# A change to a kernel

A Trainium2 kernel in raw Bass. Each change is traced through the code before it is run; then its result is given, and at the end why.

## The inputs

From the reference program:

~~~python
D_MODEL = 2048
BATCH = 1
SEQ = 256
DEPTH = 1
HEAD_DIM = 64
MIX_WIDTH = D_MODEL
A_WIDTH = MIX_WIDTH // 2
B_WIDTH = MIX_WIDTH - A_WIDTH
A_HEADS = A_WIDTH // HEAD_DIM
B_Q_HEADS = B_WIDTH // HEAD_DIM
B_KV_HEADS = max(1, B_Q_HEADS // 8)
B_GROUP = B_Q_HEADS // B_KV_HEADS
KV_B_WIDTH = B_KV_HEADS * HEAD_DIM
QKV_WIDTH = 3 * A_WIDTH + B_WIDTH + 2 * KV_B_WIDTH
DILATED_PATTERNS = ((128, 1), (512, 4), (2048, 16))
SWA_WINDOW = 128
BLOCK = 128
D_FF = ((8 * D_MODEL // 3 + 255) // 256) * 256
PLE_DIM = 256
ALIBI_MAX_BIAS = 8.0
EPS = 1e-6
kernel_name = 'hybrid_dilated_swa_macaron_layer'
_drawn_inputs = setup_inputs
def setup_inputs(seed: int = 0) -> dict:
    key = jax.random.key(seed)
    keys = jax.random.split(key, 32)
    ctr = [0]
    def nk():
        ctr[0] += 1
        return keys[ctr[0] - 1]
    def w(shape, fan_in):
        return jax.random.normal(nk(), (DEPTH,) + shape, jnp.float32) * (fan_in ** -0.5)
    def gain(n):
        return 1.0 + 0.05 * jax.random.normal(nk(), (DEPTH, n), jnp.float32)
    def small(shape, scale):
        return scale * jax.random.normal(nk(), (DEPTH,) + shape, jnp.float32)
    return {
        'x': jax.random.normal(nk(), (BATCH, SEQ, D_MODEL), jnp.float32),
        'p': jax.random.normal(nk(), (DEPTH, BATCH, SEQ, PLE_DIM), jnp.float32),
        'g_ffn1_pre': gain(D_MODEL),
        'w_ffn1_gate': w((D_MODEL, D_FF), D_MODEL),
        'w_ffn1_up': w((D_MODEL, D_FF), D_MODEL),
        'w_ffn1_down': w((D_FF, D_MODEL), D_FF),
        'g_ffn1_post': gain(D_MODEL),
        'g_mix_pre': gain(D_MODEL),
        'w_qkv': w((D_MODEL, QKV_WIDTH), D_MODEL),
        'b_qkv': small((QKV_WIDTH,), 0.02),
        'attn_sinks': small((B_KV_HEADS, B_GROUP), 1.0),
        'g_out_a': gain(A_WIDTH),
        'g_out_b': gain(B_WIDTH),
        'w_o': w((MIX_WIDTH, D_MODEL), MIX_WIDTH),
        'b_o': small((D_MODEL,), 0.02),
        'g_mix_post': gain(D_MODEL),
        'g_ffn2_pre': gain(D_MODEL),
        'w_ffn2_gate': w((D_MODEL, D_FF), D_MODEL),
        'w_ffn2_up': w((D_MODEL, D_FF), D_MODEL),
        'w_ffn2_down': w((D_FF, D_MODEL), D_FF),
        'g_ffn2_post': gain(D_MODEL),
        'g_ple_pre': gain(D_MODEL),
        'w_ple_gate': w((D_MODEL, D_MODEL), D_MODEL),
        'w_ple_proj': w((PLE_DIM, D_MODEL), PLE_DIM),
        'g_ple_post': gain(D_MODEL),
    }
def setup_inputs(seed=0):
    import zlib
    import numpy as np
    out = dict(_drawn_inputs(seed))
    spreads = {}
    factors = {'g_out_b': 2.67,
     'b_o': 4.583,
     'g_ffn2_pre': 2.939,
     'g_ffn2_post': 4.181,
     'g_ple_pre': 17.917,
     'g_out_a': 3.781,
     'g_ple_post': 3.139}
    for name, (base, spread) in spreads.items():
        noise = np.random.default_rng([zlib.crc32(name.encode()), seed]).standard_normal(out[name].shape)
        drawn = base * np.exp(spread * noise) if base else spread * noise
        out[name] = jnp.asarray(drawn.astype(out[name].dtype))
    for name, factor in factors.items():
        out[name] = (out[name] * factor).astype(out[name].dtype)
    return out
~~~

## The kernel

This version passes the check below. Parts that the changes do not touch are left out, as marked.

~~~python
from contextlib import ExitStack
import concourse.bass as bass
from concourse import mybir
F32 = mybir.dt.float32
F32R = mybir.dt.float32r
BF16 = mybir.dt.bfloat16
I32 = mybir.dt.int32
ALU = mybir.AluOpType
ACT = mybir.ActivationFunctionType
AX = mybir.AxisListType
P = 128
NB = 512
RING = 4
CPS = 2
EPS = 1e-6
HD = 64
WARM_1, WARM_2 = 6, 6
BIG = 1e30
VW = HD + 2
def layer_program(nc, x, p, g_ffn1_pre, w_ffn1_gate, w_ffn1_up, w_ffn1_down, g_ffn1_post,
                  g_mix_pre, w_qkv, b_qkv, attn_sinks, g_out_a, g_out_b, w_o, b_o, g_mix_post,
                  g_ffn2_pre, w_ffn2_gate, w_ffn2_up, w_ffn2_down, g_ffn2_post,
                  g_ple_pre, w_ple_gate, w_ple_proj, g_ple_post, out):
    _, S, D = x.shape
    F = w_ffn1_gate.shape[2]
    QKV = w_qkv.shape[2]
    PLE = p.shape[3]
    AW = g_out_a.shape[1]
    AH = AW // HD
    BH = attn_sinks.shape[1] * attn_sinks.shape[2]
    KVH = attn_sinks.shape[1]
    H = AH + BH
    T = S // P
    KC = D // P
    FC = F // P
    NBD = D // NB
    FB = F // NB
    CB = NB // P
    KS, FS = KC // CPS, FC // CPS
    QB, TAIL = QKV // NB, QKV % NB
    PC = PLE // P
# ... lines 42 to 46 left out
    S_QKV = S_DOWN1 + NBD * FS
    S_WO = S_QKV + (QB + 1) * KS
    S_FFN2 = S_WO + NBD * KS
    S_DOWN2 = S_FFN2 + 2 * KS * FB
    S_PROJ = S_DOWN2 + NBD * FS
    S_GATE = S_PROJ + NBD
    S_END = S_GATE + NBD * KS
    QH = 3 * AW
    KB = QH + BH * HD
    VB = KB + KVH * HD
    ZK, ZQ, ZKB = AW, 2 * AW, 2 * AW + BH * HD
    ZW = ZKB + KVH * HD
    QKV_BLOCKS = [(QH, NB), (KB, TAIL), (QH + NB, NB)] + [(part * AW + half * NB, NB)
                                                          for half in range(AW // NB) for part in range(3)]
    assert len(QKV_BLOCKS) == QB + 1 and sum(w for _, w in QKV_BLOCKS) == QKV
    B_QKV = 2 * FB + NBD
    B_WO = B_QKV + QB + 1
    B_FFN2 = B_WO + NBD
    B_PROJ = B_FFN2 + 2 * FB + NBD
    B_GATE = B_PROJ + NBD
    BPB = CB // CPS
    XU = KC // CPS
    U_X1 = 0
    U_H1 = U_X1 + XU
    U_MIX = U_H1 + BPB * FB
    U_O = U_MIX + XU
    U_X2 = U_O + XU
    U_H2 = U_X2 + XU
    U_P = U_H2 + BPB * FB
    U_PLE = U_P + 1
    UW = NB // BPB
    O_UNITS = list(range(XU // 2, XU)) + list(range(XU // 2))
    X_UNITS = list(range(XU))
    J_IN1, J_POST1, J_MIX, J_OB, J_OA, J_POSTM, J_IN2, J_POST2, J_PLE, J_POSTP = range(10)
    NJOB = 10
    OBLK = AW // NB
    squares = [T * (OBLK if j in (J_OA, J_OB) else NBD) for j in range(NJOB)]
    Q = [sum(squares[:j]) for j in range(NJOB + 1)]
    R_MIX, R_O, R_X2, R_PLE, R_OUT = (XU * k for k in range(5))
    CREDIT = 2
    PAIRS_B, PAIRS = BH // 2, H // 2
    NSLOT = (QB + 1) * KS
    L_KEYS = 2 * KS
    L_HEAD = L_KEYS + 2
    L_COUNT = L_KEYS + 4 * 5 + 3
    G_TAIL = (NSLOT - L_HEAD) // 2
    G_VALS = BH + AH // 2
    assert L_HEAD + 2 * (G_TAIL - 1) + 1 == NSLOT - 1 and G_TAIL - G_VALS < 4
    def slot_width(n):
        return TAIL if isinstance(n, int) and S_QKV + KS <= n < S_QKV + 2 * KS else NB
    def rows(w):
        return w[0].rearrange("(c p) n -> p c n", p=P)
    with ExitStack() as ctx:
        where = [(nc.sbuf_base + 127) // 128 * 128]
        def sb(name, shape, dt=F32):
            size = 4 if dt != BF16 else 2
            for d in shape[1:]:
                size *= d
            t = nc.alloc_sbuf_tensor_at(name, shape, dt, offset=where[0])
            where[0] += (size + 31) // 32 * 32
            return t
        def sem(name):
            return ctx.enter_context(nc.semaphore(name))
        raw = sb("raw", [P, RING, CPS, NB])
        w_high = sb("w_high", [P, RING, CPS, NB], F32R)
        w_rest = sb("w_rest", [P, RING, CPS, NB], F32R)
        x_high = sb("x_high", [P, KC, S], F32R)
        x_rest = sb("x_rest", [P, KC, S], F32R)
        resid = sb("resid", [P, T, D])
        branch = sb("branch", [P, T, D])
        silu_g = branch[:, 0, 0:T * NB].rearrange("p (t n) -> p t n", t=T)
        hidden = branch[:, 1, 0:T * NB].rearrange("p (t n) -> p t n", t=T)
        gain_row = sb("gain_row", [P, 2, NB])
        ident = sb("ident", [P, P])
        NG = 5
        G_FFN1, G_MIX, G_O, G_FFN2, G_PLE = (KC * k for k in range(NG))
        gain_T = sb("gain_T", [P, NG * KC])
        junk = sb("junk", [P, 2, NB], BF16)
        stat = sb("stat", [P, NJOB, T, NBD])
        ssum = sb("ssum", [P, NJOB, T])
        msq = sb("msq", [P, NJOB, T])
        rstd = sb("rstd", [P, NJOB, T])
        minus_half = sb("minus_half", [P, T])
        sinks = sb("sinks", [P, BH])
        spare = sb("spare", [P, 4])
        turns_from = where[0]
        h_high = sb("h_high", [P, FC, S], F32R)
        h_rest = sb("h_rest", [P, FC, S], F32R)
        turns_to = where[0]
        assert turns_to <= nc.sbuf_usable_end
        where[0] = turns_from
        z = sb("z", [P, T, ZW])
        bias_row = sb("bias_row", [P, QKV])
        vals = sb("vals", [P, T, AH + KVH, VW])
        k_swap = sb("k_swap", [P, T, KVH * HD])
        kb_T = sb("kb_T", [P, 2, S])
        qk_T = sb("qk_T", [P, 2, 2, S])
        dist_i = sb("dist_i", [P, 3 * P], I32)
# ... lines 145 to 150 left out
        score = sb("score", [P, 2, 3 * P])
        prob = sb("prob", [P, 2, 3 * P])
        PTR = 4
        prob_T = sb("prob_T", [P, PTR, 3 * P])
        peak = sb("peak", [P, 2, T])
        neg_peak = sb("neg_peak", [P, 2, T])
        neg_sinks = sb("neg_sinks", [P, BH])
        sink_e = sb("sink_e", [P, BH, T])
        denom = sb("denom", [P, 2 * T])
        assert where[0] <= turns_to
        where[0] = turns_from
        p_sb = sb("p_sb", [P, T, PLE])
        assert where[0] <= turns_from + CPS * S * 4
        p_high = sb("p_high", [P, PC, S], F32R)
        p_rest = sb("p_rest", [P, PC, S], F32R)
        emb = sb("emb", [P, T, D])
        ple_row = sb("ple_row", [P, D])
        sig = sb("sig", [P, T, NB])
        gated = sb("gated", [P, T, NB])
        assert where[0] <= turns_to
        where[0] = turns_from
        gain_in = sb("gain_in", [(NG - 1) * KC, P])
        gain1_in = sb("gain1_in", [KC, P])
        bank = [ctx.enter_context(nc.psum_tensor(f"bank{i}", [P, NB], F32)) for i in range(8)]
        acc = [bank[0:2], bank[2:4]]
        turn = bank[4:8]
        w_landed = [sem(f"w_landed{k}") for k in range(RING)]
        w_high_done, w_rest_done, w_used = sem("w_high_done"), sem("w_rest_done"), sem("w_used")
        x_landed = [sem(f"x_landed{k}") for k in range(XU)]
        gain1_landed, gains_landed = sem("gain1_landed"), sem("gains_landed")
        sinks_landed, p_landed = sem("sinks_landed"), sem("p_landed")
        row_landed = [sem("row_landed0"), sem("row_landed1")]
        bias_landed, mix_rows_landed = sem("bias_landed"), sem("mix_rows_landed")
        ple_row_landed, out_landed = sem("ple_row_landed"), sem("out_landed")
        pool_step, dve_step = sem("pool_step"), sem("dve_step")
        ident_ready, dist_ready = sem("ident_ready"), sem("dist_ready")
        gain_turned, gain_T_ready = sem("gain_turned"), sem("gain_T_ready")
        resid_ready = sem("resid_ready")
        turned = sem("turned")
        turn_high = sem("turn_high")
        turn_rest = sem("turn_rest")
        silu_ready, hidden_ready = sem("silu_ready"), sem("hidden_ready")
        squared, summed, rstd_ready = sem("squared"), sem("summed"), sem("rstd_ready")
# ... lines 194 to 202 left out
        def wait_prob_T(eng, h):
            if h < BH:
                eng.wait_ge(prob_T_b, h + 1)
            else:
                eng.wait_ge(prob_T_a, h - BH + 1)
        pair_bank, o_bank = bank[6], bank[7]
        def score_bank(g):
            return bank[0] if g > G_TAIL and (g - G_TAIL) % 2 else bank[4]
        def prob_bank(g):
            return bank[1] if g > G_TAIL and (g - G_TAIL) % 2 else bank[5]
        def blocks_for_pair(pr):
            if pr < PAIRS_B:
                return 2 if pr < PAIRS_B // 2 else 3
            return 5 if pr < (PAIRS_B + PAIRS) // 2 else 8
        def blocks_for_values(h):
            if h < BH:
                return 2
            return 6 if h < G_VALS else 9
        block = ctx.enter_context(nc.Block())
        @block.sync
        def _(sp):
            def load(n, k, src):
                if not (isinstance(n, int) and n < RING):
                    sp.wait_ge(w_rest_done, n - (RING - 1))
                sp.dma_start(raw[:, k, :, 0:src.shape[2]], src).then_inc(w_landed[k], 16)
            def load_block(n, w, slots, col, k0=0, s0=0, width=NB):
                v = rows(w)
                for s in range(s0, slots):
                    load(n + s, (k0 + s) % RING, v[:, CPS * s:CPS * s + CPS, bass.ds(col, width)])
            def ffn(n0, wg, wu, s0=0):
                load_block(n0, wg, KS, 0, s0=s0)
                load_block(n0 + KS, wu, KS, 0)
                with sp.Fori(1, FB) as i:
                    load_block(n0 + 2 * KS * i, wg, KS, NB * i)
                    load_block(n0 + KS + 2 * KS * i, wu, KS, NB * i)
            def down(n0, w, gain, blocks):
                with sp.Fori(0, NBD // 2) as j:
                    for h in range(2):
                        sp.wait_ge(branch_ready, CREDIT - 1 + blocks + 2 * j + h)
                        sp.dma_start(gain_row[:, h, :], gain[:, bass.ds(2 * NB * j + NB * h, NB)].to_broadcast([P, NB])
                                     ).then_inc(row_landed[h], 16)
                        load_block(n0 + FS * h + 2 * FS * j, w, FS, 2 * NB * j + NB * h, k0=FS * h)
            xv = x[0].rearrange("(t p) d -> p t d", p=P)
            for k in range(XU):
                sp.dma_start(resid[:, :, k * UW:(k + 1) * UW],
                             xv[:, :, k * UW:(k + 1) * UW]).then_inc(x_landed[k], 16)
                if k < RING or k % 2:
                    s = k if k < RING else RING + (k - RING) // 2
                    load(s, s % RING, rows(w_ffn1_gate)[:, CPS * s:CPS * s + CPS, 0:NB])
            ffn(S_FFN1, w_ffn1_gate, w_ffn1_up, RING + (XU - RING) // 2)
            down(S_DOWN1, w_ffn1_down, g_ffn1_post, 0)
            for i, (col, width) in enumerate(QKV_BLOCKS):
# ... lines 255 to 278 left out
            for nb in range(NBD):
                sp.wait_ge(resid_ready, R_OUT + BPB * (nb + 1))
                sp.dma_start(ov[:, :, nb * NB:(nb + 1) * NB],
                             resid[:, :, nb * NB:(nb + 1) * NB]).then_inc(out_landed, 16)
            sp.wait_ge(out_landed, 16 * NBD)
        @block.gpsimd
        def _(pool):
            steps = [0]
            def step(ins):
                steps[0] += 1
                ins.then_inc(pool_step, 1)
                pool.wait_ge(pool_step, steps[0])
            step(nc.gpsimd.memset(ident[:], 0.0))
            nc.gpsimd.affine_select(out=ident[:], in_=ident[:], compare_op=ALU.not_equal, fill=1.0,
                                    base=0, pattern=[[-1, P]], channel_multiplier=1).then_inc(ident_ready, 1)
            step(nc.gpsimd.memset(minus_half[:], -0.5))
            def factor(job):
                by = 4.0 if job in (J_POST1, J_POST2) else 1.0
                width = AW if job in (J_OA, J_OB) else D
                pool.wait_ge(summed, job + 1)
                step(nc.gpsimd.tensor_scalar(msq[:, job, :], ssum[:, job, :], by / width, by * EPS,
                                             ALU.mult, ALU.add))
                nc.gpsimd.tensor_tensor(rstd[:, job, :], msq[:, job, :], minus_half[:], ALU.pow
                                        ).then_inc(rstd_ready, 1)
            factor(J_IN1)
            factor(J_POST1)
            factor(J_MIX)
# ... lines 306 to 313 left out
            for job in (J_OB, J_OA, J_POSTM, J_IN2, J_POST2, J_PLE, J_POSTP):
                factor(job)
        @block.tensor
        def _(pe):
            def use_slot(n, k, high, rest, chunk, pair, first, last, width=NB):
                pe.wait_ge(w_rest_done, n + 1)
                for c in range(CPS):
                    for t in range(T):
                        o = pair[t][:, 0:width]
                        xh = high[:, chunk + c, t * P:(t + 1) * P]
                        xr = rest[:, chunk + c, t * P:(t + 1) * P]
                        nc.tensor.matmul(o, xh, w_high[:, k, c, 0:width], start=first and c == 0, stop=False)
                        nc.tensor.matmul(o, xh, w_rest[:, k, c, 0:width], start=False, stop=False)
                        ins = nc.tensor.matmul(o, xr, w_high[:, k, c, 0:width], start=False,
                                               stop=last and c == CPS - 1)
                ins.then_inc(w_used, 1)
            def turn_chunks(src, b):
                for c in range(CPS):
                    for t in range(T):
                        ins = nc.tensor.transpose(b[:, (c * T + t) * P:(c * T + t + 1) * P], src(t, c), ident[:])
                ins.then_inc(turned, 1)
            def turn_unit(src, u0, k, unit, sem_, need):
                pe.wait_ge(sem_, need)
                free = u0 + max(0, k - len(turn) + 1)
                if free:
                    pe.wait_ge(turn_rest, free)
                turn_chunks(lambda t, c: src(t, CPS * unit + c), turn[k % len(turn)])
            def lead_block(n0, b, u0, turn_k, units=X_UNITS, turned_before=0, width=NB):
                for k in range(turned_before, 2):
                    turn_k(k)
                for s in range(KS):
                    pe.wait_ge(turn_rest, u0 + s + 1)
                    use_slot(n0 + s, s % RING, x_high, x_rest, CPS * units[s], acc[b % 2], s == 0, s == KS - 1, width)
                    if s + 2 < KS and s + 2 >= turned_before:
                        turn_k(s + 2)
            def x_block(n0, b, units=X_UNITS, width=NB):
                for s in range(KS):
                    use_slot(n0 + s, s % RING, x_high, x_rest, CPS * units[s], acc[b % 2], s == 0, s == KS - 1, width)
            def resid_chunk(t, c):
                return resid[:, t, c * P:(c + 1) * P]
            def o_chunk(t, c):
                at = c * P if c < AW // P else ZQ + c * P - AW
                return z[:, t, at:at + P]
            def warm_up(times):
                for _ in range(times):
                    nc.tensor.matmul(bank[3][:, 0:P], ident[:], ident[:], start=True, stop=True)
            def turn_x(k):
                turn_unit(resid_chunk, U_X1, k, k, x_landed[k], 16)
                if k == 0:
                    pe.wait_ge(gain1_landed, 16)
                    nc.tensor.transpose(bank[2][:, 0:KC], gain1_in[:], ident[0:KC, 0:KC]).then_inc(gain_turned, 1)
                if k < 2:
                    warm_up(WARM_2)
            def turn_gains():
                pe.wait_ge(gains_landed, 16 * NG)
                pe.wait_ge(gain_T_ready, 1)
                n = (NG - 1) * KC
                nc.tensor.transpose(bank[2][:, 0:n], gain_in[0:n, :], ident[0:n, 0:n]).then_inc(gain_turned, 1)
            def ffn(n0, b0, u_x, u_h, f):
                even, odd = acc[b0 % 2], acc[(b0 + 1) % 2]
                def turn_hidden(i):
                    pe.wait_ge(hidden_ready, f * FB + i)
                    pe.wait_ge(turn_rest, u_h - BPB + BPB * i)
                    for j in range(BPB):
                        turn_chunks(lambda t, c: hidden[:, t, (CPS * j + c) * P:(CPS * j + c + 1) * P], turn[j])
                if f:
                    pe.wait_ge(biased, T * (NBD - 1))
                    lead_block(n0, b0, u_x, lambda k: turn_unit(resid_chunk, u_x, k, k, resid_ready, R_X2 + k + 1))
                    pe.wait_ge(biased, T * NBD)
                else:
                    lead_block(n0, b0, u_x, turn_x)
                    turn_gains()
                    pe.wait_ge(gain_T_ready, 2)
                x_block(n0 + KS, b0 + 1)
                with pe.Fori(1, FB) as i:
                    n = n0 + 2 * KS * i
                    pe.wait_ge(silu_ready, f * FB + i)
                    for s in range(KS):
                        use_slot(n + s, s % RING, x_high, x_rest, CPS * s, even, s == 0, s == KS - 1)
                        if s == 1:
                            turn_hidden(i)
                    pe.wait_ge(hidden_ready, f * FB + i)
                    for s in range(KS):
                        use_slot(n + KS + s, s % RING, x_high, x_rest, CPS * s, odd, s == 0, s == KS - 1)
                turn_hidden(FB)
            def down(n0, b0, u_h, f):
                pe.wait_ge(silu_ready, f * FB + FB)
                with pe.Fori(0, NBD // 2) as j:
                    for h in range(2):
                        pe.wait_ge(branch_ready, CREDIT - 1 + 2 * NBD * f + 2 * j + h)
                        for s in range(FS):
                            pe.wait_ge(turn_rest, u_h + s + 1)
                            use_slot(n0 + FS * h + s + 2 * FS * j, (FS * h + s) % RING, h_high, h_rest, CPS * s,
                                     acc[(b0 + h) % 2], s == 0, s == FS - 1)
            pe.wait_ge(ident_ready, 1)
            warm_up(WARM_1)
            ffn(S_FFN1, 0, U_X1, U_H1, 0)
            down(S_DOWN1, 2 * FB, U_H1, 0)
            def turn_shared_keys():
                pe.wait_ge(z_ready, 2)
                pe.wait_ge(swap_ready, 2 * T)
                pe.wait_ge(turn_rest, U_MIX + XU)
                for t in range(T):
                    nc.tensor.transpose(pair_bank[:, t * P:(t + 1) * P], z[:, t, ZKB:ZKB + P], ident[:])
                for t in range(T):
                    ins = nc.tensor.transpose(pair_bank[:, S + t * P:S + (t + 1) * P], k_swap[:, t, :], ident[:])
                ins.then_inc(pair_turned, 1)
            def turn_pair(pr):
# ... lines 422 to 426 left out
                for t in range(T):
                    ins = nc.tensor.transpose(pair_bank[:, t * P:(t + 1) * P], z[:, t, at:at + P], ident[:])
                if pr >= PAIRS_B:
                    for t in range(T):
                        ins = nc.tensor.transpose(pair_bank[:, S + t * P:S + (t + 1) * P],
                                                  z[:, t, ZK + at:ZK + at + P], ident[:])
                ins.then_inc(pair_turned, 1)
            def turn_count():
                pe.wait_ge(count_ready, 1)
                pe.wait_ge(pair_T_ready, 7)
                for c in range(3):
                    ins = nc.tensor.transpose(pair_bank[:, c * P:(c + 1) * P], count[:, c * P:(c + 1) * P], ident[:])
                ins.then_inc(count_turned, 1)
            def scores(g):
# ... lines 441 to 452 left out
                b = score_bank(g)
                nc.tensor.matmul(b[:, 0:S], q[:, P:S], k, start=True, stop=True)
                nc.tensor.matmul(b[:, S:S + P], q[:, 0:P], k[:, 0:P], start=True, stop=True).then_inc(scored, 1)
            def turn_prob(h):
                pe.wait_ge(prob_ready, h + 1)
                if h > G_TAIL:
                    if h > G_TAIL + 1:
                        wait_prob_T(pe, h - 2)
                elif h:
                    wait_prob_T(pe, h - 1)
                for c in range(3):
                    ins = nc.tensor.transpose(prob_bank(h)[:, c * P:(c + 1) * P],
                                              prob[:, h % 2, c * P:(c + 1) * P], ident[:])
                ins.then_inc(prob_turned, 1)
            def weigh(h):
                wait_prob_T(pe, h)
                pe.wait_ge(z_ready, blocks_for_values(h))
                pe.wait_ge(ones_ready, 1)
                if h % 2 == 0 and h:
                    pe.wait_ge(o_ready, h // 2)
                v = AH + h // (BH // KVH) if h < BH else h - BH
                w = prob_T[:, h % PTR, :]
                o = [o_bank[:, (h % 2 * T + t) * VW:(h % 2 * T + t + 1) * VW] for t in range(T)]
                nc.tensor.matmul(o[1], w[:, 0:P], vals[:, 0, v, :], start=True, stop=False)
                nc.tensor.matmul(o[1], w[:, P:2 * P], vals[:, 1, v, :], start=False, stop=True)
                nc.tensor.matmul(o[0], w[:, 2 * P:3 * P], vals[:, 0, v, :], start=True, stop=True
                                 ).then_inc(weighed, 1)
            def turn_mix(k):
                turn_unit(resid_chunk, U_MIX, k, k, resid_ready, R_MIX + k + 1)
            turn_mix(0)
            turn_mix(1)
            for L in range(NSLOT):
                i, s = divmod(L, KS)
                if i == 0:
                    pe.wait_ge(turn_rest, U_MIX + s + 1)
                if i >= 2 and s == 0:
                    pe.wait_ge(z_ready, i - 1)
                use_slot(S_QKV + L, s % RING, x_high, x_rest, CPS * s, acc[(B_QKV + i) % 2], s == 0, s == KS - 1,
                         QKV_BLOCKS[i][1])
                if L + 2 < XU:
                    turn_mix(L + 2)
                g = (L - L_HEAD) // 2
                if L == L_KEYS:
                    turn_shared_keys()
                elif L >= L_HEAD and L % 2 == 0:
                    if 0 < g <= G_VALS:
                        weigh(g - 1)
                    scores(g)
                elif L > L_KEYS:
                    if g >= 0:
                        turn_prob(g)
# ... lines 504 to 515 left out
            def turn_o(k):
                turn_unit(o_chunk, U_O, k, O_UNITS[k], resid_ready, R_O + k + 1)
            pe.wait_ge(o_ready, PAIRS)
            lead_block(S_WO, B_WO, U_O, turn_o, O_UNITS)
            for nb in range(1, NBD):
                if nb >= 2:
                    pe.wait_ge(biased, T * (nb - 1))
                x_block(S_WO + KS * nb, B_WO + nb, O_UNITS)
            ffn(S_FFN2, B_FFN2, U_X2, U_H2, 1)
            down(S_DOWN2, B_FFN2 + 2 * FB, U_H2, 1)
            def turn_ple(k):
                turn_unit(resid_chunk, U_PLE, k, k, resid_ready, R_PLE + k + 1)
            pe.wait_ge(p_landed, 16)
            pe.wait_ge(turn_rest, U_P)
            turn_chunks(lambda t, c: p_sb[:, t, c * P:(c + 1) * P], turn[len(turn) - 1])
            pe.wait_ge(turn_rest, U_PLE)
            for nb in range(NBD):
                if nb < 2:
# ... lines 534 to 541 left out
            for nb in range(1, NBD):
                if nb == 1:
                    pe.wait_ge(emb_ready, NBD)
                else:
                    pe.wait_ge(sig_ready, T * (nb - 1))
                x_block(S_GATE + KS * nb, B_GATE + nb)
        @block.scalar
        def _(act):
            def high(n, k):
                if isinstance(n, int) and n >= S_END:
                    return
                act.wait_ge(w_landed[k], 4 * n - 4 * k + 16)
                if not (isinstance(n, int) and n < RING):
                    act.wait_ge(w_used, n - (RING - 1))
                width = slot_width(n)
                nc.scalar.copy(w_high[:, k, :, 0:width], raw[:, k, :, 0:width]).then_inc(w_high_done, 1)
            def ahead(n, s0, count_, k0=0):
                for s in range(s0, s0 + count_):
                    high(n + s + RING, (k0 + s) % RING)
            def square(q, src, job, t, b):
                if not (isinstance(q, int) and q < 2):
                    act.wait_ge(squared, q - 1)
                nc.scalar.activation(junk[:, t % 2, :], src, ACT.Square, accum_out=stat[:, job, t, b]
                                     ).then_inc(squared, 1)
            def col(b):
                return slice(b, b + 1)
            def blk(b):
                return slice(b * NB, (b + 1) * NB)
            def x_unit(u0, k, unit, gain):
                act.wait_ge(turned, u0 + k + 1)
                for c in range(CPS):
                    ch = CPS * unit + c
                    ins = nc.scalar.activation(x_high[:, ch, :], turn[k % len(turn)][:, c * S:(c + 1) * S],
                                               ACT.Copy, scale=gain_T[:, gain + ch:gain + ch + 1])
                ins.then_inc(turn_high, 1)
            def square_resid(job, nb):
                for t in range(T):
                    square(Q[job] + T * nb + t, resid[:, t, blk(nb)], job, t, col(nb))
            def boundary(u0, gain, n0, job):
                act.wait_ge(gain_T_ready, 2)
                for k in range(XU):
                    x_unit(u0, k, k, gain)
                    if k >= RING:
                        high(n0 + k, k % RING)
                    if k % BPB == 1:
                        square_resid(job, k // BPB)
            def ffn(n0, b0, u_h, job):
                def silu(i):
                    act.wait_ge(w_used, n0 + KS + 2 * KS * i)
                    for t in range(T):
                        ins = nc.scalar.activation(silu_g[:, t, :], acc[b0 % 2][t][:], ACT.Silu,
                                                   scale=rstd[:, job, t:t + 1])
                    ins.then_inc(silu_ready, 1)
                def hidden_high(i):
                    for j in range(BPB):
                        act.wait_ge(turned, u_h - BPB + j + 1 + BPB * i)
                        nc.scalar.copy(h_high[:, bass.ds(CB * i - CB + CPS * j, CPS), :],
                                       turn[j][:].rearrange("p (c s) -> p c s", c=CPS)).then_inc(turn_high, 1)
                ahead(n0, KS - RING, RING - 1)
                act.wait_ge(rstd_ready, job + 1)
                silu(0)
                ahead(n0, KS - 1, KS + 1)
                with act.Fori(1, FB) as i:
                    n = n0 + 2 * KS * i
                    ahead(n, 0, 3)
                    hidden_high(i)
                    ahead(n, 3, KS - 4)
                    silu(i)
                    ahead(n, KS - 1, KS + 1)
                hidden_high(FB)
            def down(n0, b0, job):
                for nb in range(NBD):
                    n = n0 + FS * nb
                    ahead(n, 0, FS - 1, FS * nb)
                    act.wait_ge(w_used, n + FS)
                    for t in range(T):
                        square(Q[job] + T * nb + t, acc[(b0 + nb) % 2][t][:], job, t, col(nb))
                    ahead(n, FS - 1, 1, FS * nb)
            act.dma_start(gain1_in[:], g_ffn1_pre[0].rearrange("(c p) -> c p", p=P)).then_inc(gain1_landed, 16)
            act.wait_ge(ident_ready, 1)
            nc.scalar.activation(spare[:, 2:3], ident[:, 0:1], ACT.Silu)
            act.wait_ge(x_landed[0], 16)
            for n, g in enumerate((g_mix_pre, None, g_ffn2_pre, g_ple_pre)):
                for src, at in [(g_out_a, 0), (g_out_b, AW // P)] if g is None else [(g, 0)]:
                    v = src[0].rearrange("(c p) -> c p", p=P)
                    act.dma_start(gain_in[n * KC + at:n * KC + at + v.shape[0], :], v).then_inc(gains_landed, 16)
            act.dma_start(sinks[:], attn_sinks.rearrange("a k g -> a (k g)").to_broadcast([P, BH])
                          ).then_inc(sinks_landed, 16)
            act.wait_ge(gain_T_ready, 1)
            for k in range(XU):
                x_unit(U_X1, k, k, G_FFN1)
                high(k, k % RING)
                if k % BPB == 1:
                    square_resid(J_IN1, k // BPB)
            ffn(S_FFN1, 0, U_H1, J_IN1)
            down(S_DOWN1, 2 * FB, J_POST1)
            boundary(U_MIX, G_MIX, S_QKV, J_MIX)
            def pair_out(pr):
                act.wait_ge(pair_turned, pr + 2)
                if pr >= 2:
                    act.wait_ge(scored, 2 * pr - 2)
                n = 1 if pr < PAIRS_B else 2
                nc.scalar.copy(qk_T[:, pr % 2, 0:n, :], pair_bank[:, 0:n * S].rearrange("p (n s) -> p n s", n=n)
                               ).then_inc(pair_T_ready, 1)
            def exps(g):
                act.wait_ge(peak_ready, g + 1)
                if g >= 2:
                    act.wait_ge(prob_turned, g - 1)
                nc.scalar.activation(prob[:, g % 2, 0:S], score[:, g % 2, 0:S], ACT.Exp,
                                     bias=neg_peak[:, g % 2, 1:2], scale=HD ** -0.5)
                if g < BH:
                    nc.scalar.activation(sink_e[:, g, :], neg_peak[:, g % 2, :], ACT.Exp, bias=sinks[:, g:g + 1])
                nc.scalar.activation(prob[:, g % 2, S:S + P], score[:, g % 2, S:S + P], ACT.Exp,
                                     bias=neg_peak[:, g % 2, 0:1], scale=HD ** -0.5).then_inc(prob_ready, 1)
            def prob_T_out(h):
                act.wait_ge(prob_turned, h + 1)
                if h >= PTR:
                    act.wait_ge(weighed, h - PTR + 1)
                nc.scalar.copy(prob_T[:, h % PTR, :], prob_bank(h)[:, 0:3 * P]).then_inc(prob_T_b, 1)
            def square_o(job, b, t):
                at = (ZQ if job == J_OB else 0) + b * NB
                square(Q[job] + T * b + t, z[:, t, at:at + NB], job, t, col(b))
            act.wait_ge(sinks_landed, 16)
            for L in range(NSLOT):
                if L >= KS - RING:
                    high(S_QKV + L + RING, L % RING)
                g = (L - L_HEAD) // 2
                if L == L_KEYS:
# ... lines 670 to 691 left out
            for t in range(T):
                square_o(J_OA, 1, t)
            for k in range(XU):
                x_unit(U_O, k, O_UNITS[k], G_O)
                if k >= RING:
                    high(S_WO + k, k % RING)
            for nb in range(NBD):
                n = S_WO + KS * nb
                ahead(n, 0 if nb else KS - RING, KS - 1 if nb else RING - 1)
                for t in range(T):
                    act.wait_ge(biased, T * nb + t + 1)
                    square(Q[J_POSTM] + T * nb + t, branch[:, t, blk(nb)], J_POSTM, t, col(nb))
                ahead(n, KS - 1, 1)
            boundary(U_X2, G_FFN2, S_FFN2, J_IN2)
            ffn(S_FFN2, B_FFN2, U_H2, J_IN2)
            down(S_DOWN2, B_FFN2 + 2 * FB, J_POST2)
            act.wait_ge(turned, U_P + 1)
            nc.scalar.copy(p_high[:].rearrange("p c s -> p (c s)"), turn[len(turn) - 1][:]).then_inc(turn_high, 1)
            act.dma_start(ple_row[:], g_ple_post[:, :].to_broadcast([P, D])).then_inc(ple_row_landed, 16)
            for nb in range(NBD):
# ... lines 712 to 714 left out
                ins.then_inc(emb_ready, 1)
                high(S_GATE + nb, nb)
                if nb >= 2:
                    x_unit(U_PLE, nb - 2, nb - 2, G_PLE)
            for k in range(2, XU):
                x_unit(U_PLE, k, k, G_PLE)
                if k >= RING:
                    high(S_GATE + k, k % RING)
            for nb in range(NBD):
                square_resid(J_PLE, nb)
            for nb in range(NBD):
                n = S_GATE + KS * nb
# ... lines 727 to 740 left out
        def _(dve):
            steps = [0]
            def step(ins):
                steps[0] += 1
                ins.then_inc(dve_step, 1)
                dve.wait_ge(dve_step, steps[0])
            def rest(n, k):
                if isinstance(n, int) and n >= S_END:
                    return
                dve.wait_ge(w_high_done, n + 1)
                width = slot_width(n)
                nc.vector.tensor_tensor(w_rest[:, k, :, 0:width], raw[:, k, :, 0:width],
                                        w_high[:, k, :, 0:width].bitcast(F32), ALU.subtract).then_inc(w_rest_done, 1)
            def ahead(n, s0, count_, k0=0):
                for s in range(s0, s0 + count_):
                    rest(n + s + RING, (k0 + s) % RING)
            def blk(b):
                return slice(b * NB, (b + 1) * NB)
            def reduce(job):
                dve.wait_ge(squared, Q[job + 1])
                nc.vector.reduce_sum(ssum[:, job, :], stat[:, job, :, 0:squares[job] // T], axis=AX.X
                                     ).then_inc(summed, 1)
            def x_rest_unit(u0, k, unit, gain):
                dve.wait_ge(turn_high, u0 + k + 1)
                for c in range(CPS):
                    ch = CPS * unit + c
                    ins = nc.vector.scalar_tensor_tensor(
                        out=x_rest[:, ch, :], in0=turn[k % len(turn)][:, c * S:(c + 1) * S],
                        scalar=gain_T[:, gain + ch:gain + ch + 1], in1=x_high[:, ch, :].bitcast(F32),
                        op0=ALU.mult, op1=ALU.subtract)
                ins.then_inc(turn_rest, 1)
            def add_branch(job):
                def update(k):
                    at = slice(k * UW, (k + 1) * UW)
                    for t in range(T):
                        ins = nc.vector.scalar_tensor_tensor(out=resid[:, t, at], in0=branch[:, t, at],
                                                             scalar=rstd[:, job, t:t + 1], in1=resid[:, t, at],
                                                             op0=ALU.mult, op1=ALU.add)
                    ins.then_inc(resid_ready, 1)
                return update
            def boundary(u0, gain, n0, update):
                dve.wait_ge(gain_T_ready, 2)
                update(0)
                for k in range(XU):
                    if k + 1 < XU:
                        update(k + 1)
                    x_rest_unit(u0, k, k, gain)
                    if k >= RING:
                        rest(n0 + k, k % RING)
            def ffn(n0, b0, u_h, job, f):
                def gate_up(i):
                    dve.wait_ge(w_used, n0 + 2 * KS + 2 * KS * i)
                    dve.wait_ge(silu_ready, f * FB + 1 + i)
                    for t in range(T):
                        ins = nc.vector.scalar_tensor_tensor(out=hidden[:, t, :], in0=acc[(b0 + 1) % 2][t][:],
                                                             scalar=rstd[:, job, t:t + 1], in1=silu_g[:, t, :],
                                                             op0=ALU.mult, op1=ALU.mult)
                    ins.then_inc(hidden_ready, 1)
                def hidden_rest(i):
                    for j in range(BPB):
                        chunks = bass.ds(CB * i - CB + CPS * j, CPS)
                        dve.wait_ge(turn_high, u_h - BPB + j + 1 + BPB * i)
                        nc.vector.tensor_tensor(h_rest[:, chunks, :], turn[j][:].rearrange("p (c s) -> p c s", c=CPS),
                                                h_high[:, chunks, :].bitcast(F32), ALU.subtract).then_inc(turn_rest, 1)
                ahead(n0, KS - RING, KS + RING - 1)
                dve.wait_ge(rstd_ready, job + 1)
                gate_up(0)
                ahead(n0, 2 * KS - 1, 1)
                with dve.Fori(1, FB) as i:
                    n = n0 + 2 * KS * i
                    ahead(n, 0, 3)
                    hidden_rest(i)
                    ahead(n, 3, 2 * KS - 4)
                    gate_up(i)
                    ahead(n, 2 * KS - 1, 1)
                hidden_rest(FB)
            def down(n0, b0, job, f):
                for nb in range(NBD):
                    n = n0 + FS * nb
                    ahead(n, 0, FS - 1, FS * nb)
                    dve.wait_ge(row_landed[nb % 2], 16 * (2 * f + nb // 2 + 1))
                    for t in range(T):
                        if nb == NBD - 1 and t == T - 1:
                            reduce(job)
                        dve.wait_ge(squared, Q[job] + T * nb + t + 1)
                        ins = nc.vector.tensor_tensor(branch[:, t, blk(nb)], acc[(b0 + nb) % 2][t][:],
                                                      gain_row[:, nb % 2, :], ALU.mult)
                    ins.then_inc(branch_ready, 1)
                    ahead(n, FS - 1, 1, FS * nb)
                dve.wait_ge(branch_ready, CREDIT + (2 * f + 1) * NBD)
                dve.wait_ge(rstd_ready, job + 1)
            nc.vector.memset(spare[:, 0:1], 0.0).then_inc(branch_ready, CREDIT)
            dve.wait_ge(gain_turned, 1)
            nc.vector.tensor_copy(gain_T[:, 0:KC], bank[2][:, 0:KC]).then_inc(gain_T_ready, 1)
            dve.wait_ge(gain_T_ready, 1)
            for k in range(XU):
                x_rest_unit(U_X1, k, k, G_FFN1)
                rest(k, k % RING)
            dve.wait_ge(gain_turned, 2)
            nc.vector.tensor_copy(gain_T[:, KC:NG * KC], bank[2][:, 0:(NG - 1) * KC]).then_inc(gain_T_ready, 1)
            reduce(J_IN1)
            ffn(S_FFN1, 0, U_H1, J_IN1, 0)
            down(S_DOWN1, 2 * FB, J_POST1, 0)
            boundary(U_MIX, G_MIX, S_QKV, add_branch(J_POST1))
            reduce(J_MIX)
            def project_out(i):
                col, width = QKV_BLOCKS[i]
                dve.wait_ge(w_used, S_QKV + KS * (i + 1))
                if col < 2 * AW:
                    parts = [(0, width, col, None)]
                elif col < QH:
                    parts = [(0, width, None, (col - 2 * AW) // HD)]
                elif col < KB:
                    parts = [(0, width, ZQ + col - QH, None)]
                else:
                    parts = [(0, VB - KB, ZKB, None), (VB - KB, width, None, AH)]
                for at, to, dst, head in parts:
                    for t in range(T):
                        src, b = acc[(B_QKV + i) % 2][t][:, at:to], bias_row[:, col + at:col + to]
                        if head is None:
                            o = z[:, t, dst:dst + to - at]
                        else:
                            o = vals[:, t, head:head + (to - at) // HD, 0:HD]
                            src = src.rearrange("p (h d) -> p h d", d=HD)
                            b = b.rearrange("p (h d) -> p h d", d=HD)
                        ins = nc.vector.scalar_tensor_tensor(out=o, in0=src, scalar=rstd[:, J_MIX, t:t + 1], in1=b,
                                                             op0=ALU.mult, op1=ALU.add)
                ins.then_inc(z_ready, 1)
            def table_b():
                dve.wait_ge(dist_ready, 2)
                step(nc.vector.tensor_copy(dist[:], dist_i[:]))
                step(nc.vector.tensor_scalar(dist_b[:], dist[:], 0.0, BIG, ALU.is_lt, ALU.mult))
                step(nc.vector.tensor_scalar(count[:], dist[:], float(P), BIG, ALU.is_ge, ALU.mult))
                step(nc.vector.tensor_tensor(dist_b[:], dist_b[:], count[:], ALU.add))
                step(nc.vector.tensor_tensor(dist_b[:], dist_b[:], dist[:], ALU.add))
                dve.wait_ge(sinks_landed, 16)
                step(nc.vector.tensor_scalar(neg_sinks[:], sinks[:], -1.0, None, ALU.mult))
            def table_near():
                step(nc.vector.tensor_scalar(count[:], dist[:], float(P), None, ALU.is_le))
            def table_dilated(dil):
                step(nc.vector.tensor_scalar(bits[:], dist_i[:], dil - 1, None, ALU.bitwise_and))
                step(nc.vector.tensor_copy(dist_a[:], bits[:]))
                step(nc.vector.scalar_tensor_tensor(out=count[:], in0=dist_a[:], scalar=0.0, in1=count[:],
                                                    op0=ALU.is_equal, op1=ALU.add))
            def table_count():
                nc.vector.scalar_tensor_tensor(out=count[:], in0=dist[:], scalar=0.0, in1=count[:],
                                               op0=ALU.is_ge, op1=ALU.mult).then_inc(count_ready, 1)
                dve.wait_ge(count_ready, 1)
            def table_a():
                step(nc.vector.tensor_scalar(dist_a[:], count[:], 0.0, BIG, ALU.is_equal, ALU.mult))
                step(nc.vector.tensor_tensor(dist_a[:], dist_a[:], dist[:], ALU.add))
# ... lines 892 to 909 left out
            def prob_T_out(h):
                dve.wait_ge(prob_turned, h + 1)
                dve.wait_ge(weighed, h - PTR + 1)
                nc.vector.tensor_tensor(prob_T[:, h % PTR, :], prob_bank(h)[:, 0:3 * P], count_T[:], ALU.mult
                                        ).then_inc(prob_T_a, 1)
# ... lines 915 to 930 left out
            def scale_o(k):
                unit = O_UNITS[k]
                job = J_OA if unit < XU // 2 else J_OB
                at = unit * UW if unit < XU // 2 else ZQ - AW + unit * UW
                for t in range(T):
                    ins = nc.vector.tensor_scalar(z[:, t, at:at + UW], z[:, t, at:at + UW], rstd[:, job, t:t + 1],
                                                  None, ALU.mult)
                ins.then_inc(resid_ready, 1)
            for L in range(NSLOT):
# ... lines 940 to 967 left out
                if L == L_HEAD + 2 * BH + 6 + 2 * T * OBLK:
                    dve.wait_ge(rstd_ready, J_OB + 1)
                    dve.wait_ge(o_ready, PAIRS_B)
                    for k in range(XU // 2):
                        scale_o(k)
                if s == KS - 1:
# ... lines 974 to 998 left out
            def gain_mix(nb, last):
                for t in range(T):
                    if last and t == T - 1:
                        reduce(J_POSTM)
                    dve.wait_ge(squared, Q[J_POSTM] + T * nb + t + 1)
                    ins = nc.vector.tensor_tensor(branch[:, t, blk(nb)], branch[:, t, blk(nb)],
                                                  bias_row[:, D + nb * NB:D + (nb + 1) * NB], ALU.mult)
                ins.then_inc(branch_ready, 1)
# ... lines 1007 to 1027 left out
            nc.vector.tensor_tensor(p_rest[:].rearrange("p c s -> p (c s)"), turn[len(turn) - 1][:],
                                    p_high[:].rearrange("p c s -> p (c s)").bitcast(F32), ALU.subtract
                                    ).then_inc(turn_rest, 1)
            for k in range(XU):
                if k + 1 < XU:
# ... lines 1033 to 1060 left out
_OUT = (1, 256, 2048)
def kernel(**inputs):
# ... lines 1063 to 1067 left out
    for name, value in inputs.items():
        a = _np.ascontiguousarray(value)
        arrays[f"in_{name}"] = a
        args[name] = nc.dram_tensor(f"in_{name}", a.shape, mybir.dt.from_np(a.dtype), kind="ExternalInput").ap()
    out = nc.dram_tensor("out_h", _OUT, F32, kind="ExternalOutput").ap()
# ... lines 1073 to 1076 left out
~~~

## The check

Each version is built for the chip and then run in the instruction-level simulator with its race detector on. The run must end, and the outputs must be finite and agree with the reference within bounds. A version can fail by a data race, a semaphore race, a deadlock, NaN or inf, wrong values, a read of memory that it has not written, or a refusal by the build. The simulator fills memory that was never written with NaN and refuses most reads of bytes that still belong to an earlier tile. The race detector takes semaphore waits and drains, with what follows from them, as order. Queue order serves between TensorE's matmuls and transposes, except in the row-tile case below; on another engine it does not order a compute instruction's write after an earlier compute instruction's read, whatever the distance. It also counts as data races, when nothing orders them, two engines on one PSUM bank and 32-partition quadrant, reads included; two matmuls from different row tiles of one tiling mode into one bank and quadrant; and two Pool instructions in which different Q7 cores both read or both write the same 16 partitions, the cores being counted from each operand's start partition. A wait on an engine's compute instruction covers its earlier compute instructions. Most reads of SBUF or PSUM bytes last written under another tensor's name are refused, padding included.

## Change 1, to the kernel above

~~~diff
--- before.py
+++ after.py
@@ -366,9 +366,8 @@
                     warm_up(WARM_2)
             def turn_gains():
                 pe.wait_ge(gains_landed, 16 * NG)
-                pe.wait_ge(gain_T_ready, 1)
                 n = (NG - 1) * KC
-                nc.tensor.transpose(bank[2][:, 0:n], gain_in[0:n, :], ident[0:n, 0:n]).then_inc(gain_turned, 1)
+                nc.tensor.transpose(turn[3][:, 0:n], gain_in[0:n, :], ident[0:n, 0:n]).then_inc(gain_turned, 1)
             def ffn(n0, b0, u_x, u_h, f):
                 even, odd = acc[b0 % 2], acc[(b0 + 1) % 2]
                 def turn_hidden(i):
@@ -382,8 +381,7 @@
                     pe.wait_ge(biased, T * NBD)
                 else:
                     lead_block(n0, b0, u_x, turn_x)
-                    turn_gains()
-                    pe.wait_ge(gain_T_ready, 2)
+                    pe.wait_ge(gain_T_ready, 1)
                 x_block(n0 + KS, b0 + 1)
                 with pe.Fori(1, FB) as i:
                     n = n0 + 2 * KS * i
@@ -479,6 +477,7 @@
                                  ).then_inc(weighed, 1)
             def turn_mix(k):
                 turn_unit(resid_chunk, U_MIX, k, k, resid_ready, R_MIX + k + 1)
+            turn_gains()
             turn_mix(0)
             turn_mix(1)
             for L in range(NSLOT):
@@ -620,19 +619,18 @@
             act.dma_start(gain1_in[:], g_ffn1_pre[0].rearrange("(c p) -> c p", p=P)).then_inc(gain1_landed, 16)
             act.wait_ge(ident_ready, 1)
             nc.scalar.activation(spare[:, 2:3], ident[:, 0:1], ACT.Silu)
-            act.wait_ge(x_landed[0], 16)
+            act.wait_ge(gain_T_ready, 1)
+            for k in range(XU):
+                x_unit(U_X1, k, k, G_FFN1)
+                high(k, k % RING)
+                if k % BPB == 1:
+                    square_resid(J_IN1, k // BPB)
             for n, g in enumerate((g_mix_pre, None, g_ffn2_pre, g_ple_pre)):
                 for src, at in [(g_out_a, 0), (g_out_b, AW // P)] if g is None else [(g, 0)]:
                     v = src[0].rearrange("(c p) -> c p", p=P)
                     act.dma_start(gain_in[n * KC + at:n * KC + at + v.shape[0], :], v).then_inc(gains_landed, 16)
             act.dma_start(sinks[:], attn_sinks.rearrange("a k g -> a (k g)").to_broadcast([P, BH])
                           ).then_inc(sinks_landed, 16)
-            act.wait_ge(gain_T_ready, 1)
-            for k in range(XU):
-                x_unit(U_X1, k, k, G_FFN1)
-                high(k, k % RING)
-                if k % BPB == 1:
-                    square_resid(J_IN1, k // BPB)
             ffn(S_FFN1, 0, U_H1, J_IN1)
             down(S_DOWN1, 2 * FB, J_POST1)
             boundary(U_MIX, G_MIX, S_QKV, J_MIX)
@@ -836,11 +834,11 @@
             for k in range(XU):
                 x_rest_unit(U_X1, k, k, G_FFN1)
                 rest(k, k % RING)
-            dve.wait_ge(gain_turned, 2)
-            nc.vector.tensor_copy(gain_T[:, KC:NG * KC], bank[2][:, 0:(NG - 1) * KC]).then_inc(gain_T_ready, 1)
             reduce(J_IN1)
             ffn(S_FFN1, 0, U_H1, J_IN1, 0)
             down(S_DOWN1, 2 * FB, J_POST1, 0)
+            dve.wait_ge(gain_turned, 2)
+            nc.vector.tensor_copy(gain_T[:, KC:NG * KC], turn[3][:, 0:(NG - 1) * KC]).then_inc(gain_T_ready, 1)
             boundary(U_MIX, G_MIX, S_QKV, add_branch(J_POST1))
             reduce(J_MIX)
             def project_out(i):
~~~

### Trace

1. The diff, hunk by hunk.
 - `turn_gains`: drops `pe.wait_ge(gain_T_ready, 1)`; the output moves from `bank[2]` to `turn[3]`, which is bank 7.
 - PE `ffn`, f=0: drops the `turn_gains()` call; the `gain_T_ready` wait goes from 2 to 1.
 - PE: `turn_gains()` now stands before `turn_mix(0)`, after the first `down`.
 - ACT: drops the `x_landed[0]` wait; the five `gain_in` DMAs and the sinks DMA move behind the U_X1 loop.
 - DVE: the wait `gain_turned` 2 and the copy to `gain_T[:, KC:NG*KC]` move behind `down`, now reading `turn[3]`.

2. Sizes: D=2048, KC=16, S=256, T=2, XU=8, CB=4, BPB=2. D_FF=5632, so FC=44 and FB=11. U_X1=0, U_H1=8, U_MIX=8+22=30, NG=5.

3. Is `gains_landed` still reachable? The loop issues `g_mix_pre`, `g_out_a`, `g_out_b`, `g_ffn2_pre`, `g_ple_pre`: five DMAs, 80 in all, equal to `16 * NG`. No engine has to advance for them except ACT through the U_X1 loop, whose gate `gain_T_ready` 1 comes from DVE after the first gain transpose. PE meets `turn_gains` after `down`, and DVE meets `gain_turned` 2 after its own `down`. ACT `boundary` waits for `gain_T_ready` 2, which DVE gives before its boundary. The order has no cycle.

4. Does bank 2 stay ordered? `x_block(n0 + KS, 1)` writes `acc[1]`, banks 2 and 3. DVE's only read there now is the first gain copy, whose increment makes `gain_T_ready` 1, and PE waits for that value. Covered.

5. Is bank 7 free at `turn_gains`? In FFN1 the hidden turns use `turn[0]` and `turn[1]` only. The last earlier user of `turn[3]` is U_X1 unit k=7; DVE reads it and raises `turn_rest` to 8, ACT having read before through `turn_high`. PE in `down` has waited for `turn_rest` up to 30. Afterwards `turn_mix(3)` runs at L=1 behind `turn_rest` 32, which DVE raises after the gain copy in its own queue order, with completion covered by the wait on a later instruction. A 64-partition transpose input gives output [128, 64] in PSUM, and `turn[3][:, 0:64]` is a legal DVE source. Bank 7 holds up.

6. What lies under `gain_in`? After `turns_from = where[0]` the code allocates `h_high`, then resets `where[0] = turns_from` and allocates `gain_in`, [64, 128] fp32. So `gain_in` occupies bytes 0 to 511 of the region on partitions 0 to 63, and `gain1_in` bytes 512 to 1023. `h_high` starts at the same byte, on 128 partitions, 44·256·4 = 45056 bytes each.

7. Who writes `h_high`? In the first FFN trip, i=1, j=0, ACT waits `turned` ≥ 8−2+0+1+2 = 9 and copies into `h_high[:, bass.ds(0, 2), :]`, bytes 0 to 2047 of the region. That covers all of `gain_in`. Middle and last trips (i=6, chunks 20 to 23; i=11, chunks 40 to 43) lie above it.

8. Is that copy ordered after the `gain_in` DMAs? Before the change, PE waited for `gains_landed` 80 in `turn_gains` ahead of every hidden turn, so `turned` 9 carried the order. Now PE's path to `turned` 9 is: `lead_block`, `gain_T_ready` 1, `x_block`, `silu_ready`, `hidden_ready` 1, `turn_rest` 8. None of these follows from `gains_landed`. ACT itself waits on `rstd_ready`, `w_used`, `turned`, `w_landed`; the latter belong to SP's weight DMAs. The only `gains_landed` wait printed is in the later `turn_gains`. The Trainium skill's DMA page says only the full completion count means the data landed; issuing from ACT's own queue orders nothing. So the DMA writes and the ACT copy write the same bytes with no order, on every run: a write-write race. In time the DMAs would normally be long finished, but the detector takes semaphores.

9. What does `turn_gains` then read? PE has waited through `down` for the hidden units, so the `h_high` copy is ordered before it. The bytes of `gain_in` were last written under the name `h_high`, and the transpose would give FFN activations as gains. This comes after all of FFN1.

10. Remaining places. `gain1_in` is read by PE at k=0, ahead of `gain_turned` 1, so its overwrite is ordered. The sinks DMA is waited for by ACT and by DVE in `table_b` at `sinks_landed` 16, and `sinks` lies outside the shared region. Dropping `x_landed[0]` leaves ACT ordered to x data through `turned`; `square_resid(J_IN1, 0)` after k=1 reads columns of units 0 and 1, both behind `turned` 2. The left-out lines (kernel, pair_o, scores, soften, turn_pair) do not bear on this.

11. Weighing: two faults share one cause, the aliasing of `gain_in` and `h_high`. The unordered overwrite in `hidden_high(1)` is met first and holds on every schedule; the stale read in `turn_gains` comes far later. The forecast is a data race, with the stale read as the alternative if the overwrite goes unreported.

Verdict before the run: it fails with a data race (chance of passing: 2 in 100).

### Result

The version failed with a data race.

~~~text
RaceCondition: Single-core race (core 0)
WRITE(h_high_67) without proper synchronization with prior op WRITE(gain_in_97) that updates gains_landed to 16, but this WRITE only waited on gains_landed >= 0. The prior op is SDMA packets on HWDGE queue of Activation (qActDynamicHW) engines 0,1,2,3,4,5,6,7,8,9,10,11,12,13,14,15 (#1 on engine 0).
Prior Instruction I-6761 : ACT DMACopy out=[dt.float32@gain_in_97_set:[[128, 16], [1, 128]]] in=[dt.float32@in_g_mix_pre_set:[[128, 16], [1, 128]]] queue=qActDynamicHW mode=Copy oob_is_err=True cce_op=AluOpType.bypass single_packet=False ant_dge_precooked=True  update:S[gains_landed]+=16
Current Instruction I-6852 : ACT TensorCopy out=[dt.float32r@h_high_67_set:R[Activation_tmp_6861][[11264, 128], [1, 512]]] in=[dt.float32@bank4_set:[[512, 128], [1, 512]]]  update:S[turn_high]++1
~~~

## Trying a fix

Step 8 found it: `gains_landed >= 0` shows ACT reaching the `h_high_67` copy without waiting for the `gain_in_97` DMA. A repair must separate their lifetimes or their bytes. By the printed sizes, 208 KiB leaves at most 480 bytes for `gain_in`'s 512, so its DMAs go behind ACT's first `down`.

~~~diff
--- before.py
+++ after.py
@@ -626,12 +626,12 @@
                 if k % BPB == 1:
                     square_resid(J_IN1, k // BPB)
+            act.dma_start(sinks[:], attn_sinks.rearrange("a k g -> a (k g)").to_broadcast([P, BH])
+                          ).then_inc(sinks_landed, 16)
+            ffn(S_FFN1, 0, U_H1, J_IN1)
+            down(S_DOWN1, 2 * FB, J_POST1)
             for n, g in enumerate((g_mix_pre, None, g_ffn2_pre, g_ple_pre)):
                 for src, at in [(g_out_a, 0), (g_out_b, AW // P)] if g is None else [(g, 0)]:
                     v = src[0].rearrange("(c p) -> c p", p=P)
                     act.dma_start(gain_in[n * KC + at:n * KC + at + v.shape[0], :], v).then_inc(gains_landed, 16)
-            act.dma_start(sinks[:], attn_sinks.rearrange("a k g -> a (k g)").to_broadcast([P, BH])
-                          ).then_inc(sinks_landed, 16)
-            ffn(S_FFN1, 0, U_H1, J_IN1)
-            down(S_DOWN1, 2 * FB, J_POST1)
             boundary(U_MIX, G_MIX, S_QKV, J_MIX)
             def pair_out(pr):
~~~

ACT's last `w_used` wait in `down` reaches `S_QKV`, so every matmul on `h_high` is finished, and behind `turn_rest` so are the ACT writes and DVE reads. PE then reads freshly landed `gain_in` after 80, before its matmuls release the `z` writes over those bytes. No engine owes ACT anything before the DMAs, so no cycle appears. The left-out loads at the boundary and bank 7's new use, untested so far, are the remaining risk. Chance of passing: 89 in 100.

The patched version passed the check.

The run confirms that `gain_in` now lands behind the first `down`'s use of `h_high`; no chip ran it. It cures the fault and keeps the late turn, but gives up loading the gains during FFN1: PE waits for them at the boundary. "No engine owes ACT anything before the DMAs" is false: ACT gets there only through `act.wait_ge(w_used, n + FS)`, which PE must serve. The cycle-free order stands. The forecast's stated risk was the left-out loads and bank 7's new use; the loads cannot be checked from the printed lines.

## Why change 1 failed

The deciding rule comes from the Trainium skill's page on DMA: only the full completion count shows that data has landed, and issuing the DMA from ACT does not order its writes before a later ACT copy. Before change 1, PE's `pe.wait_ge(gains_landed, 16 * NG)` ahead of the hidden turns ordered the gain DMAs before ACT's first copy into `h_high`; change 1 moved that wait behind the copy.

A chip is harmed too: even with the DMAs early, the late transpose reads activations from `h_high` as gains. That follows from the code; not run.

The trace in hindsight. The forecast was right, by the true cause. Steps 6 to 8 decided it.

Step 3 is false at "No engine has to advance for them except ACT": the loop waits for `turned` up to 8, and `high(4, 0)` to `high(7, 3)` wait for `w_used` 1 to 4, so PE and DVE must advance. Its finding of no cycle stands.

Step 8's "would normally be long finished" is a guess about timing. Step 9 says without condition that the bytes were last written under the name `h_high`; by step 8 nothing orders the two writes, so this holds only where the DMAs land before the copy, and it was not run. As for the stale read, the patched version does not have it, since its gain DMAs start after the last use of `h_high` in FFN1 and its transpose waits for them.

To carry over. When a wait on a DMA's semaphore moves later, list every buffer that shares bytes with the DMA's destination and check that each first write there still follows from a wait for the DMA's full count, and that every read of the DMA's data comes before that write. If the DMA itself moves behind the other buffer's use, check that it follows that buffer's last read and write.
